# Token mixer, layer norms and two-choice routing over 64 experts

A Trainium2 kernel in Tile, and a series of changes to it. Each change is traced through the code, then its result is given.

The mixer walks 2048 tokens in four chunks of 512, computes projections, spatial gating and a scan, and a first layer norm writes `scr["h"]` while `route` and `plan` rank the experts by load and reserve table slots for them. Phase 3 runs units of at most 128 slots: four fixed experts, then five periods of 13 positions made of small experts in pairs, one big expert with two blocks, and five middle experts. Expert weights arrive in 12 pieces per expert through two slot rings of 12 and 14 tiles, tracked by `held` and `freed`, and pieces of single-expert blocks are split into high and low parts before their matmuls. `norm2` then adds the two rows per token of `scr["y"]` and normalises. Tile derives the semaphores from tile accesses, so the rings are governed by the order in which pieces are written and declared free.

## The inputs

The reference program's inputs, by name, type and shape:

~~~text
x: float32 [1, 2048, 1024]
w_in: float32 [1, 1024, 3080]
conv_w: float32 [1, 4, 1536]
a_log: float32 [1, 4]
dt_bias: float32 [1, 4]
dn_norm_w: float32 [1, 128]
sgu_ln_g: float32 [1, 512]
sgu_ln_b: float32 [1, 512]
w_spatial: float32 [1, 4, 128, 128]
b_spatial: float32 [1, 4, 128]
w_out: float32 [1, 1024, 1024]
ln1_g: float32 [1, 1024]
ln1_b: float32 [1, 1024]
w_router_group: float32 [1, 1024, 8]
b_router_group: float32 [1, 8]
w_router_expert: float32 [1, 1024, 64]
b_router_expert: float32 [1, 64]
w_gate: float32 [1, 64, 1024, 512]
w_up: float32 [1, 64, 1024, 512]
w_down: float32 [1, 64, 512, 1024]
ln2_g: float32 [1, 1024]
ln2_b: float32 [1, 1024]
~~~

## The kernel

This version passes the check below. Parts that the changes do not touch are left out, as marked.

~~~python
from contextlib import ExitStack
import numpy as np
import concourse.bass as bass
import concourse.tile as tile
from concourse import mybir
from concourse.masks import make_identity
F32 = mybir.dt.float32
FR = mybir.dt.float32r
BF = mybir.dt.bfloat16
I32 = mybir.dt.int32
U32 = mybir.dt.uint32
AF = mybir.ActivationFunctionType
OP = mybir.AluOpType
AX = mybir.AxisListType
PSUM = bass.MemoryType.PSUM
P = 128
D = 1024
S = 2048
NT = S // P
CH = 512
NCH = S // CH
TPC = CH // P
H = 4
KD = D // P
NE = 64
DE = 512
ALPHA = 2.0 ** 0.25
LN_EPS = 1e-5
RMS_EPS = 1e-6
NF, NPER, PAIR, MID = 4, 5, 6, 5
PER = PAIR + 2 + MID
LAST = NPER * (1 + MID)
UNITS = NF + NPER * PER
RING = 12, 14
NR = sum(RING)
SENT = 4096
def bc(ap, shape):
    return ap.to_broadcast(shape)
def chain(*gens):
    for g in gens:
        yield from g
class Threads:
    def __init__(self):
        self.t = 0.0
        self.side = []
    def add(self, gen, prio, delay=0):
        s = [prio, self.t + delay, gen, True]
        self.side.append(s)
        self.side.sort(key=lambda x: x[0])
        return s
    def step(self, s):
# ... lines 52 to 59 left out
    def ready(self):
        for s in self.side:
            if s[1] <= self.t:
                return s
        return None
# ... lines 65 to 73 left out
    def finish(self, *streams):
        self.until(lambda: not any(s[3] for s in (streams or self.side)))
    def until(self, cond):
        while not cond():
            s = self.ready()
            if s is None:
                s = min(self.side, key=lambda x: x[1])
            self.step(s)
class K:
    def __init__(self, tc, ins, out, scr):
        self.tc, self.nc, self.i, self.out, self.scr = tc, tc.nc, ins, out, scr
    def split(self, hi, lo, src, engine=None):
        nc = self.nc
        nc.scalar.activation(hi, src, AF.Copy)
        (engine or nc.vector).tensor_tensor(lo, src, hi.bitcast(F32), OP.subtract)
    def mm3(self, out, xh, xl, wh, wl, start, stop):
        nc = self.nc
        nc.tensor.matmul(out, xh, wh, start=start, stop=False)
        nc.tensor.matmul(out, xh, wl, start=False, stop=False)
        nc.tensor.matmul(out, xl, wh, start=False, stop=stop)
    def consts(self, pool):
        nc = self.nc
        self.ident = pool.tile([P, P], F32, name="ident")
        make_identity(nc, self.ident)
        self.half = pool.tile([P, 16], F32, name="half")
        nc.vector.memset(self.half, -0.5)
    def rpow(self, out, in_, w):
        self.nc.gpsimd.tensor_tensor(out, in_, self.half[:, :w], OP.pow)
    def mixer(self, base, keep, moe_load):
# ... lines 103 to 105 left out
        CB = 16
        NB = P // CB
        W = TPC * H
        sh = [P, TPC, H]
        WP = 1040
        right = ExitStack()
        left = ExitStack()
        def pool(ctx, name, bufs, side, space=None):
            kw = {"space": space} if space is not None else {}
            return ctx.enter_context(tc.tile_pool(name=name, bufs=bufs, side=side, reuse_waits="tile", **kw))
# ... lines 116 to 125 left out
        def prefill():
            if prefills:
                dst, src = prefills.pop()
                nc.sync.dma_start(dst.rearrange("p (a b) -> p a b", b=512), src)
        def mask(m):
            return bc(m.unsqueeze(1), hb)
        def rows(v):
            return bc(v.unsqueeze(2), hb)
        class Feed:
            def __init__(f, wp, pieces, parts, depth=2, ahead=2, width=WP):
                f.parts, f.width = parts, width
                f.wp, f.src, f.raw, f.out, f.depth, f.ahead = wp, list(pieces), [], [], depth, ahead
                f.next_load = f.next_split = f.next_get = 0
                f.limit = len(f.src)
            def load(f):
                while f.next_load < len(f.src) and f.next_load < f.next_split + f.depth:
                    ap, n, width, dst = f.src[f.next_load]
                    r = f.wp.tile([P, f.width], F32, tag="raw", bufs=f.depth, name="wr")
# ... lines 144 to 147 left out
            def split(f):
                ap, n, width, dst = f.src[f.next_split]
                if dst is None:
                    hi = f.wp.tile([P, f.width], FR, tag="hi", bufs=f.parts, name="whi")[:, :n * width].rearrange("p (k n) -> p k n", k=n)
                    lo = f.wp.tile([P, f.width], FR, tag="lo", bufs=f.parts, name="wlo")[:, :n * width].rearrange("p (k n) -> p k n", k=n)
# ... lines 153 to 158 left out
                f.load()
            def get(f):
                f.next_get += 1
                while f.next_split < min(f.limit, f.next_get + f.ahead):
                    f.split()
                return f.out.pop(0)
        GV = [(0, 4), (4, 4)]
        ORDER = list(range(16, 20)) + list(range(16))
        PART = [5, 15]
        for j in range(2):
            ORDER.insert(ORDER.index(PART[j]), 20 + j)
        def xtile():
            return (xp.tile([P, 2, CH], FR, tag="xh", name="xh"), xp.tile([P, 2, CH], FR, tag="xl", name="xl"))
        def pieces(c):
            xq = [(I["xT"][c, :, 2 * q:2 * q + 2, :], 2, CH, xtile) for q in range(4)]
            wv = [(I["w_v"][0, :, k:k + n, :], n, 260, None) for k, n in GV]
            pcs = [xq[0], wv[0], xq[1], xq[2], wv[1], xq[3]]
            pcs += [(I["w_v"][1, :, k:k + n, :], n, 260, None) for k, n in GV]
            for m in ORDER:
                pcs.append((I["w_out"][:, 2 * c + m - 20:2 * c + m - 19, :], 1, D, None) if m >= 20 else (I["w_q"][m], KD, P, None))
            return pcs
        def part_out(o, j):
            hi, lo = o.feed.get()
            nc.sync.dma_start(self.scr["w"][0][:, 2 * o.c + j, :], hi[:, 0, :].bitcast(F32))
            nc.sync.dma_start(self.scr["w"][1][:, 2 * o.c + j, :], lo[:, 0, :].bitcast(F32))
# ... lines 184 to 187 left out
        ones = cp.tile([P, P], F32, name="ones")
        nc.vector.memset(ones, 1.0)
        tri = cp.tile([P, P], F32, name="tri")
        nc.gpsimd.affine_select(tri, ones, pattern=[[1, P]], compare_op=OP.is_ge, fill=0.0,
                                base=0, channel_multiplier=-1)
        gts = cp.tile([P, P], F32, name="gts")
        nc.gpsimd.affine_select(gts, ones, pattern=[[-1, P]], compare_op=OP.is_gt, fill=0.0,
                                base=0, channel_multiplier=1)
        convw = cp.tile([P, 12, 4], F32, name="convw")
        nc.sync.dma_start(convw, I["conv_w"])
        alog = cp.tile([P, H], F32, name="alog")
        nc.sync.dma_start(alog, I["a_log"].partition_broadcast(P))
        dtb = cp.tile([P, H], F32, name="dtb")
        nc.sync.dma_start(dtb, I["dt_b"].partition_broadcast(P))
        sgg = cp.tile([P, H], F32, name="sgg")
        nc.sync.dma_start(sgg, I["sgu_g"])
        sgb = cp.tile([P, H], F32, name="sgb")
        nc.sync.dma_start(sgb, I["sgu_b"])
        dnw = cp.tile([P, 1], F32, name="dnw")
        nc.sync.dma_start(dnw, I["dn_w"])
        wsT = cp.tile(hb, F32, name="wsT")
        nc.sync.dma_start(wsT, I["w_sp"])
        cst = cp.tile(hb, F32, name="cst")
        nc.sync.dma_start(cst.rearrange("p g t -> p (g t)"), I["b_sp"].partition_broadcast(P))
        fill = bp.tile([P, CH + 3], I32, tag="pj", name="fill")[:, :CH]
        blk = {P: ones}
        hf = {}
        bm = {}
        id16 = cp.tile([P, CB, CB], F32, name="id16")
        hpos = cp.tile([P, 16], F32, name="hpos")
        carry = cp.tile([P, 12, 3], F32, name="carry")
        St = [sp.tile(hb, F32, name=f"S{z}", bufs=1) for z in range(2)]
        def setup():
            nc.gpsimd.affine_select(wsT, wsT, pattern=[[0, H], [1, P]], compare_op=OP.is_ge, fill=0.0,
                                    base=0, channel_multiplier=-1)
            nc.gpsimd.memset(fill, SENT)
            nc.vector.memset(carry, 0.0)
            nc.vector.memset(St[0], 0.0)
            nc.vector.memset(hpos, 0.5)
            for b in (16, 32, 64):
                t = cp.tile([P, P], F32, name=f"blk{b}")
                tv = t.rearrange("p (a c) -> p a c", c=b)
                nc.gpsimd.affine_select(tv, ones.rearrange("p (a c) -> p a c", c=b),
                                        pattern=[[-b, P // b], [0, b]], compare_op=OP.is_ge,
                                        fill=0.0, base=0, channel_multiplier=1)
                nc.gpsimd.affine_select(tv, tv, pattern=[[b, P // b], [0, b]], compare_op=OP.is_ge,
                                        fill=0.0, base=b - 1, channel_multiplier=-1)
                blk[b] = t
            for b in (16, 32, 64):
                t = cp.tile([P, P], F32, name=f"bm{b}")
# ... lines 238 to 240 left out
                for z in range(2):
                    hf[b, z] = cp.tile([P, 1], F32, name=f"hf{b}_{z}")
                nc.vector.tensor_reduce(hf[b, 1], t, AX.X, OP.max)
                nc.vector.tensor_scalar(hf[b, 0], hf[b, 1], -1.0, 1.0, op0=OP.mult, op1=OP.add)
            nc.gpsimd.affine_select(id16, bc(ones[:, 0:1].unsqueeze(2), [P, CB, CB]), pattern=[[1, CB], [-1, CB]],
                                    compare_op=OP.is_equal, fill=0.0, base=0, channel_multiplier=0)
            nc.scalar.activation(alog, alog, AF.Exp)
        def setup_cst():
            pr = psd.tile([P, 512], F32, tag="dn", name="prs")
            nc.tensor.matmul(pr, ones, wsT.rearrange("p g t -> p (g t)"), start=True, stop=True)
            for g in range(H):
                nc.vector.scalar_tensor_tensor(cst[:, g, :], pr[:, g * P:(g + 1) * P], sgb[:, g:g + 1], cst[:, g, :],
                                               OP.mult, OP.add)
        prefills = []
        tv = self.scr["tab"].rearrange("(p r) c -> p (r c)", p=P)
        for z in range(2):
            prefills.append((tv[:, z * 2048:(z + 1) * 2048], bc(fill.unsqueeze(1), [P, 4, 512])))
        def four(lhsT, rhs, name):
            p = psd.tile(hb, F32, tag="dn", name=name)
            for h in range(H):
                nc.tensor.matmul(p[:, h, :], lhsT(h), rhs(h), start=True, stop=True)
            return p
        def tfour(src, name):
            p = psd.tile(hb, F32, tag="dn", name=name)
            for h in range(H):
                nc.tensor.transpose(p[:, h, :], src(h), ident)
            return p
        def sumsq(pt, out4):
            sq = tp.tile(hb, F32, tag="ta", bufs=5, name="sq")
            nc.scalar.activation(sq, pt, AF.Square)
            nc.vector.tensor_reduce(out4, sq, AX.X, OP.add)
        class O:
            pass
        def xsl(t, k, s):
            return t[k // 2][:, k % 2, s]
        def xpiece(o, q):
            while len(o.xh) <= q:
                h, l = o.feed.get()
                o.xh.append(h), o.xl.append(l)
        def tokmajor(o, width, fin):
            ps = [psb.tile([P, 512], F32, tag="big", name="pz") for _ in range(TPC)]
# ... lines 282 to 292 left out
        def chmajor(o, m, fin, last=False):
# ... lines 294 to 299 left out
            ps = psb.tile([P, 512], F32, tag="big", name="pm")
# ... lines 301 to 307 left out
        def conv(o, m, out):
            def fin(ps):
                pj = bp.tile([P, CH + 3], F32, tag="pj", name="pj")
# ... lines 311 to 318 left out
        def start(c):
            o = O()
            o.c, o.tiles = c, 0
            o.xh, o.xl, o.late, o.feed = [], [], None, feed
            feed.limit = (c + 1) * 30
            return o
        def main_a(o, prev, side, done):
            if prev is not None:
                done(prev.vp)
            o.ba = sp.tile([P, TPC, 8], F32, tag="ba", name="ba", bufs=1)
            o.vg = [bp.tile([P, 512], F32, tag="kv", name="vg", bufs=5) for _ in range(TPC)]
            def fin0(t, ps):
                nc.vector.tensor_copy(o.ba[:, t, :], ps[:, :8])
                nc.scalar.activation(o.vg[t][:, :252], ps[:, 8:260], AF.Gelu_apprx_tanh)
            def fin1(t, ps):
                nc.scalar.activation(o.vg[t][:, 252:], ps[:, :260], AF.Gelu_apprx_tanh)
            def finu(h):
                return lambda ps: nc.scalar.activation(o.uT[:, h, :], ps, AF.Gelu_apprx_tanh)
# ... lines 337 to 343 left out
            o.uT = bp.tile([P, H, CH], F32, tag="G", name="uT", bufs=1)
# ... lines 345 to 349 left out
        def main_b(o, prev, side, done):
# ... lines 351 to 353 left out
            for h in range(H):
# ... lines 355 to 357 left out
                ks.append(bp.tile([P, CH], F32, tag="kv", name="kT", bufs=5))
# ... lines 359 to 362 left out
            for h in range(H):
# ... lines 364 to 366 left out
                v = bp.tile([P, CH], F32, tag="kv", name="vT", bufs=5)
# ... lines 368 to 371 left out
            o.qT = [fp.tile([P, CH], F32, tag="qT", name="qT") for _ in range(H)]
# ... lines 373 to 378 left out
            o.zT = fp.tile([P, H, CH], F32, tag="zT", name="zT", bufs=1)
            def finz(h):
                def f(ps):
                    nc.scalar.activation(o.zT[:, h, :], ps, AF.Silu)
                    nc.vector.tensor_scalar(o.zT[:, h, :], o.zT[:, h, :], dnw, None, op0=OP.mult)
                return f
# ... lines 385 to 387 left out
        def gate_norm(o):
            o.mv, o.rs = [], []
            for t in range(TPC):
                mv = sp.tile([P, H, 2], F32, tag="mv", bufs=4, name="mv")
                for g in range(H):
                    st = sp.tile([P, 6], F32, tag="st", name="st")
                    nc.vector.bn_stats(st, o.vg[t][:, g * P:(g + 1) * P])
                    nc.vector.bn_aggr(mv[:, g, :], st)
                rs = sp.tile([P, H], F32, tag="rs", bufs=4, name="rs")
# ... lines 397 to 406 left out
        def gating(o):
            for t in range(TPC):
                pm = four(lambda g: o.vg[t][:, g * P:(g + 1) * P], lambda g: wsT[:, g, :], "pmx")
                yt = tp.tile(hb, F32, tag="ta", bufs=5, name="yts")
# ... lines 411 to 415 left out
        def gates(o):
            ba = o.ba
            g3 = sp.tile(sh, F32, tag="g3", name="g3", bufs=1)
            ab = sp.tile(sh, F32, tag="gab", name="gab", bufs=1)
            mx = sp.tile(sh, F32, tag="gmx", name="gmx", bufs=1)
            be = sp.tile(sh, F32, tag="be", name="be", bufs=1)
            bsq = o.bsq = sp.tile(sh, F32, tag="bsq", name="bsq", bufs=1)
# ... lines 423 to 435 left out
            pg = psd.tile([P, 512], F32, tag="dn", name="pg")
# ... lines 437 to 439 left out
            o.eg = sp.tile([P, 3, TPC, H], F32, tag="eg", name="eg")
# ... lines 441 to 443 left out
            for t in range(TPC):
                gm = tp.tile(hb, F32, tag="ta", bufs=5, name="gm")
# ... lines 446 to 448 left out
            for t in range(TPC):
                yield from scanned(o, t)
                pd = psd.tile([P, 512], F32, tag="dn", name="pd")
                nc.tensor.matmul(pd, gts, gms[t].rearrange("p h i -> p (h i)"), start=True, stop=True)
                d = fp.tile(hb, F32, tag="dec", name="dec")
# ... lines 454 to 457 left out
                yield 860, 0
        def blocks(d):
            return d.rearrange("w b r s -> (b r) w s")
        def scanned(o, t):
            while o.prev is not None and o.prev.tiles <= t:
                yield 0, 500
        def after(s):
            while s[3]:
                yield 0, 500
        def ktrans(o, ks):
            o.kt = [fp.tile(hb, F32, tag="kt", name="kt") for _ in range(TPC)]
            rk = o.rk = sp.tile(sh, F32, tag="rk", name="rk", bufs=1)
# ... lines 470 to 475 left out
        def kprep(o):
            o.ktT = []
            G = o.G = bp.tile([P, TPC, H, P], F32, tag="G", name="G", bufs=1)
            Gc = sp.tile([P, W, CB], F32, tag="Gc", name="Gc", bufs=1)
# ... lines 480 to 489 left out
            for t in range(TPC):
                p2 = tfour(lambda h: o.kt[t][:, h, :], "p2")
                kT = fp.tile(hb, F32, tag="ktT", name="ktT")
# ... lines 493 to 495 left out
            for t in range(TPC):
# ... lines 497 to 499 left out
                gd = tp.tile(hb, F32, tag="ta", bufs=5, name="gd")
# ... lines 501 to 505 left out
            L = sp.tile([P, CB, CB], F32, tag="L", name="L", bufs=1)
            nc.sync.dma_start(L, self.scr["blk"][0].rearrange("w b r s -> (w b) r s"))
            o.L = L
        def merge(o):
            yield 0, 5000
            Tt = sp.tile([P, CB, CB], F32, tag="Tt", name="Tt", bufs=1)
            nc.vector.tensor_copy(Tt, id16)
            pr = sp.tile([P, CB, CB], F32, tag="pr", name="pr", bufs=1)
# ... lines 514 to 517 left out
            Ti = sp.tile([P, CB, CB], F32, tag="L", name="Ti", bufs=1)
# ... lines 519 to 524 left out
            for z in range(2):
                d = sp.tile([P, W, CB], F32, tag=("Gc", "pr")[z], name=f"xy{z}", bufs=1)
# ... lines 527 to 530 left out
            def expand(m, c, b):
                nc.vector.tensor_tensor(m.rearrange("p h (n s) -> p h n s", s=b), bc(c.unsqueeze(2), [P, H, P // b, b]),
                                        bc(blk[b].rearrange("p (n s) -> p n s", s=b).unsqueeze(1), [P, H, P // b, b]), OP.mult)
            def bmask(t, b):
                B = bp.tile(hb, F32, tag="B", name="B", bufs=3)
                nc.gpsimd.tensor_tensor(B, o.G[:, t], mask(bm[b]), OP.mult)
                return B
            def narrow(lhsT, rhs, b, name):
                p = psd.tile([P, 512], F32, tag="dn", name=name)[:, :H * b].rearrange("p (h s) -> p h s", s=b)
                for h in range(H):
                    nc.tensor.matmul(p[:, h, :], lhsT[:, h, :], rhs[:, h, :], start=True, stop=True)
                return p
            def steps(t):
                X, Yc = (c[:, t * H:(t + 1) * H, :] for c in XYc)
                B = bmask(t, CB)
                Y = bp.tile(hb, F32, tag="Y", name="Y", bufs=TPC)
                expand(Y, Yc, CB)
                yield 0
                for b in (16, 32, 64):
                    p1 = narrow(B, X, b, "pq")
                    Q = bp.tile([P, H, P // 2], F32, tag="Q", name="Q")[:, :, :b]
# ... lines 552 to 554 left out
                    if b < 64:
                        B = bmask(t, 2 * b)
                        N = bp.tile([P, H, 2 * b], F32, tag=f"X{2 * b}", name="X", bufs=TPC)
                    else:
                        N = o.T[t]
                    nc.vector.tensor_scalar(N[:, :, :b], X, hf[b, 0], None, op0=OP.mult)
                    nc.vector.scalar_tensor_tensor(N[:, :, b:], X, hf[b, 1], p2, OP.mult, OP.subtract)
                    X = N
                    if b == 16:
                        o.T.append(fp.tile(hb, F32, tag="T", name="T"))
# ... lines 565 to 579 left out
        def vprep(o, vs):
            o.vb = []
            for t in range(TPC):
                pt = tfour(lambda h: vs[h][:, t * P:(t + 1) * P], "ptv")
                v = fp.tile(hb, F32, tag="vb", name="vb")
                nc.vector.tensor_tensor(v, pt, rows(o.bsq[:, t, :]), OP.mult)
                o.vb.append(v)
                yield 440, 500
        def qprep(o):
            o.rq = rq = sp.tile([P, TPC, H], F32, tag="rq", name="rq")
# ... lines 590 to 596 left out
            o.rq2 = sp.tile([P, TPC, H], F32, tag="rq2", name="rq2")
            nc.vector.tensor_tensor(o.rq2, rq, rq, OP.mult)
        def attn(o):
            o.at = []
            for t in range(TPC):
                tsl = slice(t * P, (t + 1) * P)
                pa = four(lambda h: o.ktT[t][:, h, :], lambda h: o.qT[h][:, tsl], "pa")
                nc.vector.tensor_tensor(o.dec[t], pa, o.dec[t], OP.mult)
                o.at.append(o.dec[t])
                yield 870, 0
        def scan(o):
            o.outs = []
            def out(t, y, ro):
# ... lines 610 to 613 left out
                yt = tp.tile(hb, F32, tag="ta", bufs=5, name="ytd")
# ... lines 615 to 617 left out
            for t in range(TPC):
# ... lines 619 to 621 left out
                R = tp.tile(hb, F32, tag="R", bufs=1, name="R")
# ... lines 623 to 627 left out
                y = tp.tile(hb, F32, tag="o", name="o")
                nc.vector.tensor_tensor(y, po, rows(o.eg[:, 0, t, :]), OP.mult)
                pv = four(lambda h: o.T[t][:, h, :], lambda h: R[:, h, :], "pv")
                V = tp.tile(hb, F32, tag="V", bufs=1, name="V")
# ... lines 632 to 640 left out
                ro = sp.tile([P, H], F32, tag="ro", name="ro")
# ... lines 642 to 669 left out
        g1 = cp2.tile([P, D], F32, name="g1")
        nc.sync.dma_start(g1, I["ln1_g"].partition_broadcast(P))
        b1 = cp2.tile([P, D], F32, name="b1")
        nc.sync.dma_start(b1, I["ln1_b"].partition_broadcast(P))
        wr = cp2.tile([P, KD, 72], F32, name="wr")
        nc.sync.dma_start(wr, I["w_r"])
        br = cp2.tile([P, 72], F32, name="br")
        nc.sync.dma_start(br, I["b_r"].partition_broadcast(P))
        io64 = cp2.tile([P, NE], F32, name="io64")
        nc.gpsimd.iota(io64, pattern=[[1, NE]], base=0, channel_multiplier=0, allow_small_or_imprecise_dtypes=True)
        rec = cp2.tile([P, NT, 2, 4], I32, name="rec")
# ... lines 681 to 684 left out
        onesb = cp2.tile([P, P], BF, name="onesb")
        nc.vector.memset(onesb, 1.0)
        lts = cp2.tile([P, P], BF, name="lts")
        nc.gpsimd.affine_select(lts, onesb, pattern=[[1, P]], compare_op=OP.is_gt, fill=0.0,
                                base=0, channel_multiplier=-1)
        eacc = cp2.tile([P, NE], BF, name="eacc")
# ... lines 691 to 693 left out
        def ytile(kp, n):
            return lambda: (yp.tile([P, 2, CH], FR, tag="yh", name="yh").rearrange("p a (b n) -> p (a b) n", n=n),
                            yp.tile([P, 2, CH], FR, tag="yl", name="yl").rearrange("p a (b n) -> p (a b) n", n=n))
        units = [(c, 0, TPC) for c in range(NCH - 1)] + [(NCH - 1, 0, 2), (NCH - 1, 2, 1), (NCH - 1, 3, 1)]
        KEPT = NCH - 2
        pcs = []
        for c, t0, nt in units:
            kp = 1024 // (nt * P)
            pcs += [(self.scr["yT"][c, :, k:k + kp, t0 * P:(t0 + nt) * P], kp, nt * P, ytile(kp, nt * P)) for k in range(0, KD, kp)]
        feed = Feed(wp2, pcs, 0, ahead=0, width=1024)
        wq, kept = [], {}
        def wload():
            if not todo:
                return
            u, z, k = todo.pop(0)
            q = [wpool.tile([P, 2, 512], FR, tag=f"w{j}{'' if u < KEPT else (z, k)}", bufs=3 if u < KEPT else 1, name=f"wo{j}") for j in range(2)]
            for j in range(2):
                nc.sync.dma_start(q[j].bitcast(F32), self.scr["w"][j][:, k:k + 2, z * 512:(z + 1) * 512])
            if u == KEPT:
                kept[z, k] = q
            wq.append(q)
        todo = [(u, z, k) for u in range(KEPT + 1) for z in range(2) for k in range(0, KD, 2)]
        def wget():
            q = wq.pop(0)
            if todo and (todo[0][0] < KEPT or kept):
                wload()
            return q
        NXR, rows_of = 6, []
        keep["ring"] = {i: [] for i in range(NF)}
        loads = [lambda i=n // 12, k=n % 12: keep["ring"][i].append(self.load1(i, k)) for n in range(NR)]
        def main_c(o, side):
            c, t0, nt = o.unit
            kp = 1024 // (nt * P)
            o.xr, o.ln, o.done, yy = [], 0, 0, []
            o.st = sp2.tile([P, TPC, 2, 6], F32, tag="st", name="st2")
            def residual(t):
                rows_of.append((o, t))
                if len(rows_of) > NXR:
                    v, z = rows_of[-1 - NXR]
                    run.until(lambda: v.done > z)
                tt = c * TPC + t0 + t
                o.xr.append(bp2.tile([P, D], F32, tag="xr", bufs=NXR, name="xr"))
                nc.sync.dma_start(o.xr[t], I["x"][tt * P:(tt + 1) * P, :])
            for z in range(2):
                ps = [psb.tile([P, 512], F32, tag="big", name="po2") for _ in range(nt)]
                for k in range(KD):
                    if z == 0 and k % kp == 0:
                        yy.append(feed.get())
                    if k % 2 == 0:
                        w = kept[z, k] if o.last else wget()
                    if z == 0 and k < min(nt, 2):
                        residual(k)
                    if z == 0 and k >= KD - 2:
                        for t in range(k - KD + 4, nt, 2):
                            residual(t)
                    for t in range(nt):
                        yh, yl = (v[:, k % kp, t * P:(t + 1) * P] for v in yy[k // kp])
                        self.mm3(ps[t], yh, yl, w[0][:, k % 2, :], w[1][:, k % 2, :], k == 0, k == KD - 1)
                        yield 650
                    if z == 1 and (k + 1) % kp == 0 and feed.next_split < len(pcs):
                        feed.split()
                    if u >= KEPT and len(loads) > RING[1]:
                        loads.pop(0)()
                    if z == 1 and k < nt:
                        nc.vector.bn_stats(o.st[:, k, 0, :], o.xr[k][:, :512])
                zz = slice(z * 512, (z + 1) * 512)
                for t in range(nt):
                    nc.vector.scalar_tensor_tensor(o.xr[t][:, zz], o.xr[t][:, zz], ALPHA, ps[t], OP.mult, OP.add)
            side(norm(o), 1)
            bc = side(logits(o), 2, 13000)
            o.rt = side(chain(after(bc), *([after(o.before.rt)] if o.before is not None else []), route(o)), 3)
        def norm(o):
            c, t0, nt = o.unit
            mv = sp2.tile([P, TPC, 2], F32, tag="mv", name="mv2")
            rs = sp2.tile([P, 2, TPC], F32, tag="rs", name="rs2")
# ... lines 769 to 782 left out
            for t in range(nt + 1):
                if t < nt:
                    nc.scalar.activation(o.xr[t], o.xr[t], AF.Identity, bias=rs[:, 1, t:t + 1], scale=rs[:, 0, t:t + 1])
                if t > 0:
                    xr = o.xr[t - 1]
                    nc.vector.tensor_tensor(xr, xr, g1, OP.mult)
                    (nc.gpsimd if t % 2 else nc.vector).tensor_tensor(xr, xr, b1, OP.add)
                    o.ln = t
                yield 0, 500
        def logits(o):
            c, t0, nt = o.unit
            t0 += c * TPC
            o.pl = psd.tile([P, TPC, 72], F32, tag="dn", name="pl")
            for t, xr in enumerate(o.xr):
                while o.ln <= t:
                    yield 0, 5500
                hT = bp2.tile([P, KD, P], F32, tag="hT0", name="hTw")
                for z in range(2):
                    pt = tfour(lambda k: xr[:, (4 * z + k) * P:(4 * z + k + 1) * P], "pt")
                    nc.scalar.activation(hT[:, 4 * z:4 * z + 4, :], pt, AF.Copy)
                yield 880, 2500
                (nc.scalar if o.last else nc.sync).dma_start(self.scr["h"][(t0 + t) * P:(t0 + t + 1) * P, :], xr)
                o.done = t + 1
                for k in range(KD):
                    nc.tensor.matmul(o.pl[:, t, :], hT[:, k, :], wr[:, k, :], start=k == 0, stop=k == KD - 1)
                yield 1000, 0
        def route(o):
            c, t0, nt = o.unit
            lg = sp2.tile([P, TPC, 72], F32, tag="lg", name="lg")[:, :nt]
            nc.vector.tensor_tensor(lg, o.pl[:, :nt], bc(br.unsqueeze(1), [P, nt, 72]), OP.add)
            yield from self.route(c * TPC + t0, lg, sp2, psd, io64, rec, onesb, lts, eacc, scat)
        prev.sc = run.add(chain(attn(prev), scan(prev)), 0)
# ... lines 815 to 818 left out
        for _ in range(TPC + 1):
            run.step(prev.sc)
        for u, unit in enumerate(units):
            o = O()
            o.unit, o.before, o.last = unit, before, u > KEPT
# ... lines 824 to 835 left out
        moe_load()
        while loads:
            loads.pop(0)()
        run.finish()
        self.plan(keep, cp2, psd, plan, onesb, eacc)
        psall.close()
    def plan_consts(self, keep, cp):
        nc = self.nc
        per = [P, NPER, PER]
        c = {}
        def iota(name, shape, pattern, base, mult, sl=None, dt=F32):
            if name not in c:
                c[name] = cp.tile(shape, dt, name="p" + name)
            nc.gpsimd.iota(c[name] if sl is None else c[name][:, :, sl], pattern=pattern, base=base,
                           channel_multiplier=mult, allow_small_or_imprecise_dtypes=True)
        big = slice(PAIR, PAIR + 2)
        iota("rank", per, [[PAIR, NPER], [1, PAIR]], LAST, 0, slice(0, PAIR))
        iota("rank", per, [[1, NPER], [0, 2]], 0, 0, big)
        iota("rank", per, [[MID, NPER], [1, MID]], NPER, 0, slice(PAIR + 2, PER))
        iota("base", per, [[0, NPER], [0, PER]], 0, NE)
        iota("base", per, [[0, NPER], [0, 1]], P * NE, NE, slice(PAIR + 1, PAIR + 2))
        nc.gpsimd.iota(keep["rows"][:, :NF], pattern=[[1, NF]], base=0, channel_multiplier=NE)
        iota("ecol", [NE, P], [[0, P]], 0, 1, dt=BF)
        iota("tie", [P, NE], [[1, NE]], 0, 0)
        iota("tiec", [NE, 1], [[0, 1]], 0, 1)
        nc.vector.tensor_scalar(c["tie"][:, :NF], c["tie"][:, :NF], 1e6, None, op0=OP.add)
        nc.vector.tensor_scalar(c["tiec"][:NF], c["tiec"][:NF], 1e6, None, op0=OP.add)
        return c
    def plan(self, keep, cp, psd, c, onesb, eacc):
        nc = self.nc
        LB = UNITS - NF
        pc = psd.tile([P, NE], F32, tag="dn", name="pc")
        nc.tensor.matmul(pc, onesb, eacc, start=True, stop=True)
        pcc = psd.tile([NE, 1], F32, tag="dn", name="pcc")
        nc.tensor.matmul(pcc, eacc, onesb[:, 0:1], start=True, stop=True)
        key, kc = cp.tile([P, NE], F32, name="pkey"), cp.tile([NE, 1], F32, name="kc")
        nc.vector.scalar_tensor_tensor(kc, pcc, float(NE), c["tiec"], OP.mult, OP.subtract)
        nc.vector.scalar_tensor_tensor(key, pc, float(NE), c["tie"], OP.mult, OP.subtract)
        more = cp.tile([NE, NE], BF, name="more")
        nc.vector.tensor_scalar(more, key[:NE], kc, None, op0=OP.is_lt)
        prc = psd.tile([NE, 1], F32, tag="dn", name="prc")
        nc.tensor.matmul(prc, more, onesb[:NE, 0:1], start=True, stop=True)
        prr = psd.tile([P, NE], F32, tag="dn", name="prr")
        nc.tensor.matmul(prr, onesb[:NE], more, start=True, stop=True)
        rank, hit = cp.tile([NE, 1], F32, name="rank"), cp.tile([NE, LB], BF, name="phit")
        nc.vector.tensor_copy(rank, prc)
        flat = "p a b -> p (a b)"
        nc.vector.tensor_scalar(hit, c["rank"][:NE].rearrange(flat), rank, None, op0=OP.is_equal)
        pp = psd.tile([P, LB], F32, tag="dn", name="pperm")
        nc.tensor.matmul(pp, c["ecol"], hit, start=True, stop=True)
        nc.vector.tensor_copy(keep["perm"], pp[0:1, :])
        rows = keep["rows"][:, NF:].rearrange("p (a b) -> p a b", b=PER)
        nc.vector.tensor_tensor(rows, pp.rearrange("p (a b) -> p a b", b=PER), c["base"], OP.add)
        h = P // 2
        nc.vector.tensor_scalar(rows[h:, :, 0:PAIR:2], rows[h:, :, 1:PAIR:2], -h * NE, None, op0=OP.add)
        cap, t, ov = keep["cap"], cp.tile([P, NE], F32, name="ptmp"), keep["ov"]
        nb = cp.tile([P, NE], I32, name="nb")
        nc.vector.tensor_scalar(t, prr, float(NPER), float(P), op0=OP.is_lt, op1=OP.mult)
        nc.vector.tensor_scalar(cap, prr, float(LAST), -float(h), op0=OP.is_ge, op1=OP.mult)
        nc.vector.tensor_tensor(cap, cap, t, OP.add)
        nc.vector.memset(cap[:, :NF], 0.0)
        nc.vector.tensor_scalar(cap, cap, float(P), None, op0=OP.add)
        nc.vector.tensor_tensor(t, pc, cap, OP.subtract)
# ... lines 899 to 901 left out
        n = cp.tile([P, 1], F32, name="nov")
        nc.vector.tensor_reduce(n, ov, AX.X, OP.add)
        nc.vector.tensor_copy(keep["n"], n)
    def route(self, t0, lg, sp, psd, io64, rec, onesb, lts, eacc, scat):
        tc, nc = self.tc, self.nc
        T = lg.shape[1]
        def s3(n, tag, dt=F32):
            return sp.tile([P, TPC, n], dt, tag=tag, name=tag)[:, :T]
# ... lines 910 to 942 left out
        E = sp.tile([P, TPC, 2, NE], F32, tag="E", name="E")[:, :T]
        EB = s3(64, "EB", BF)
# ... lines 945 to 948 left out
        pp = psd.tile([P, T, NE], F32, tag="dn", name="pp2")
# ... lines 950 to 971 left out
        row = sp.tile([P, TPC, 2], I32, tag="row", bufs=6, name="row")[:, :T]
# ... lines 973 to 987 left out
    def phase3(self, ctx, keep, gb):
        tc, nc, I = self.tc, self.nc, self.i
        LEAD = 3
        NX = 3
        NL = 33
        NU = 6
        cp = ctx.enter_context(tc.tile_pool(name="p3c", bufs=1))
        wp = ctx.enter_context(tc.tile_pool(name="p3w", bufs=LEAD + 1))
        tp = ctx.enter_context(tc.tile_pool(name="p3t", bufs=2))
        ps_g = ctx.enter_context(tc.tile_pool(name="p3pg", bufs=4, space=PSUM))
        ps_d = ctx.enter_context(tc.tile_pool(name="p3pd", bufs=2, space=PSUM))
        ps_t = ctx.enter_context(tc.tile_pool(name="p3pt", bufs=2, space=PSUM))
        ident = self.ident
        XG = [cp.tile([P, D], F32, name=f"XG{z}") for z in range(NX)]
        for z in range(NX):
            nc.vector.memset(XG[z], 0.0)
        tix = cp.tile([P, UNITS + NU, 4], I32, name="tix")
        lists = [cp.tile([P, NL + 1, 13], I32, name=f"lists{z}") for z in range(2)]
        scatters = []
        def ioff(ap):
            return bass.IndirectOffsetOnAxis(ap=ap.bitcast(U32), axis=0)
        def table(i, rows):
            nc.gpsimd.indirect_dma_start(out=tix[:, i, :], out_offset=None, in_=self.scr["tab"], in_offset=ioff(rows),
                                         bounds_check=S * NE - 1, oob_is_err=False)
        def further():
            ov = keep["ov"]
            cum = [cp.tile([P, NE], F32, name=f"cum{z}") for z in range(2)]
# ... lines 1015 to 1020 left out
            el = cp.tile([P, NL + 1], F32, name="el")
            bl = cp.tile([P, NL + 1], F32, name="bl")
            bb = cp.tile([P, NL + 1], F32, name="bb")
            li = cp.tile([P, NL + 1], F32, name="li")
            nc.gpsimd.iota(li, pattern=[[1, NL + 1]], base=0, channel_multiplier=0, allow_small_or_imprecise_dtypes=True)
            io = cp.tile([P, NE], F32, name="io")
            nc.gpsimd.iota(io, pattern=[[1, NE]], base=0, channel_multiplier=0, allow_small_or_imprecise_dtypes=True)
            for z in range(0, NL + 1, 8):
                n = min(8, NL + 1 - z)
                zz = slice(z, z + n)
                t = tp.tile([P, 512], F32, tag="lt", name="lt", bufs=1).rearrange("p (l e) -> p l e", e=NE)[:, :n]
# ... lines 1032 to 1041 left out
            pt64 = cp.tile([P, 1], F32, name="pt64")
            nc.gpsimd.iota(pt64, pattern=[[0, 1]], base=0, channel_multiplier=NE, allow_small_or_imprecise_dtypes=True)
            nc.vector.scalar_tensor_tensor(bl, bl, float(NE), bc(pt64, [P, NL + 1]), OP.mult, OP.add)
            wrow = cp.tile([P, 12], F32, name="wrow")
# ... lines 1046 to 1049 left out
            nc.vector.scalar_tensor_tensor(lists[0][:, :, :12], bc(el.unsqueeze(2), [P, NL + 1, 12]), float(P * 12),
                                           bc(wrow.unsqueeze(1), [P, NL + 1, 12]), OP.mult, OP.add)
            nc.vector.memset(tix[:, UNITS:, :], SENT)
        we = I["w_e"].rearrange("e p k n -> (e p k) n")
        def load1(i, k):
            if i < NF:
                return self.load1(i, k)
            r = self.piece()
            if i < UNITS:
                if k == 0:
                    expert[i] = nc.values_load(keep["perm"][0:1, i - NF:i - NF + 1], engines=[mybir.EngineType.SP],
                                               min_val=0, max_val=NE - 1)
                nc.sync.dma_start(r, I["w_e"][bass.ds(expert[i], 1), :, k, :].rearrange("a p n -> (a p) n"))
            else:
                nc.gpsimd.indirect_dma_start(out=r, out_offset=None, in_=we, in_offset=ioff(lists[0][:, i - UNITS, k:k + 1]),
                                             bounds_check=NE * P * 12 - 1, oob_is_err=False)
            return r
# ... lines 1067 to 1069 left out
        def run(lo, hi, ring):
            blocks, todo = [], []
            for i in range(lo, hi):
                j = (i - NF) % PER if NF <= i < UNITS else PER
                if j < PAIR and j % 2:
# ... lines 1075 to 1077 left out
                g.two = j < PAIR
                g.units = [i, i + 1] if g.two else [i]
                again = j == PAIR + 1
                g.keeps = j == PAIR
                g.idx = tix[:, i, :]
                g.ws = blocks[-1].ws if again else [list(ring.get(u, ())) for u in g.units]
                if not again:
                    todo += [(g, s, k) for k in range(len(g.ws[0]), 12) for s in range(len(g.units))]
                g.x = XG[len(blocks) % NX]
                g.n = len(blocks)
                blocks.append(g)
            queue = []
            for n in range(len(blocks) + 1):
                for k in range(KD):
                    if n and 4 <= k and not blocks[n - 1].two:
                        queue.append((blocks[n - 1], KD + k - 4))
                    if n < len(blocks) and not blocks[n].two:
                        queue.append((blocks[n], k))
            def loads():
                while todo and self.room() is not None:
                    g, s, k = todo.pop(0)
                    g.ws[s].append(load1(g.units[s], k))
            def used(g, s, k):
                if not g.keeps:
                    self.freed.add(g.ws[s][k].name)
                loads()
            def ahead(n=LEAD):
                while queue and len(waiting) < n and len(queue[0][0].ws[0]) > queue[0][1]:
                    g, k = queue.pop(0)
                    hi_, lo_ = wp.tile([P, D], FR, tag="hi", name="ehi"), wp.tile([P, D], FR, tag="lo", name="elo")
                    self.split(hi_, lo_, g.ws[0][k])
                    waiting.append((hi_, lo_))
                    used(g, 0, k)
            waiting = []
            def part():
                ahead(1)
                p = waiting.pop(0)
                ahead()
                return p
            def after(g, n):
                n += g.n
                return blocks[n] if n < len(blocks) else None
            def slots(g):
                if g is not None:
                    i = g.i
                    table(i, keep["rows"][:, i:i + 1] if i < UNITS else lists[0][:, i - UNITS, 12:13])
            def rows(g):
                if g is not None:
                    nc.gpsimd.indirect_dma_start(out=g.x, out_offset=None, in_=self.scr["h"],
                                                 in_offset=ioff(g.idx[:, 0:1]), bounds_check=S - 1, oob_is_err=False)
            def transp(g):
                if g is None:
                    return
                if g.two:
                    g.xT = tp.tile([P, KD, P], F32, tag="xh", name="exT")
                else:
                    g.xh = tp.tile([P, KD, P], FR, tag="xh", name="exh")
                    g.xl = tp.tile([P, KD, P], FR, tag="xl", name="exl")
                for z in range(2):
                    pt = ps_t.tile([P, 4, P], F32, tag="tr", name="ept")
# ... lines 1138 to 1144 left out
            def residual(g):
                if g is not None:
                    g.f = tp.tile([P, D], F32, tag="f", name="f", bufs=3)
                    nc.scalar.activation(g.f, g.x, AF.Identity, scale=g.idx[:, 3:4].bitcast(F32))
            H2 = P // 2
            two = [slice(0, H2), slice(H2, P)]
            def gate_up(g, k):
                if k == 0:
                    g.pg = ps_g.tile([P, DE], F32, tag="gu", name="pg3")
                    g.pu = ps_g.tile([P, DE], F32, tag="gu", name="pu3")
# ... lines 1155 to 1165 left out
            def hidden(g):
                g.sg = tp.tile([P, DE], F32, tag="sg", name="sg")
                nc.scalar.activation(g.sg, g.pg, AF.Silu)
                nc.vector.tensor_tensor(g.sg, g.sg, g.pu, OP.mult)
            def hidden_t(g):
                if g is None:
                    return
                pt = ps_t.tile([P, 4, P], F32, tag="tr", name="hpt")
                for k in range(4):
                    nc.tensor.transpose(pt[:, k, :], g.sg[:, k * P:(k + 1) * P], ident)
                if g.two:
                    g.hT = tp.tile([P, 4, P], F32, tag="hT0", name="hTw")
                    nc.scalar.activation(g.hT, pt, AF.Copy)
                else:
                    g.hT = [tp.tile([P, 4, P], FR, tag=f"hT{z}", name=f"hT{z}") for z in range(2)]
                    self.split(*g.hT, pt)
                g.pd = [ps_d.tile([P, 512], F32, tag="dn", name="epd") for _ in range(2)]
# ... lines 1183 to 1261 left out
    def norm2(self, ctx, g2, b2):
        tc, nc, I = self.tc, self.nc, self.i
        yp = ctx.enter_context(tc.tile_pool(name="p4y", bufs=NT))
        sp = ctx.enter_context(tc.tile_pool(name="p4s", bufs=4))
        y = self.scr["y"].rearrange("(t j) d -> t j d", j=2)
        def load(t):
            f = yp.tile([P, 2, D], F32, tag="y", name="y4")
            nc.sync.dma_start(f, y[t * P:(t + 1) * P])
            return f
        def add(eng, t):
            if t < NT:
                eng.tensor_tensor(todo[t][:, 0, :], todo[t][:, 0, :], todo[t][:, 1, :], OP.add)
        def stats(t, f):
# ... lines 1275 to 1277 left out
            st, rs = sp.tile([P, 2, 6], F32, tag="st", name="st4"), sp.tile([P, 2], F32, tag="rs", name="rs4")
            for z in range(2):
                nc.vector.bn_stats(st[:, z, :], o[:, z * 512:(z + 1) * 512])
            mv = sp.tile([P, 2], F32, tag="mv", name="mv4")
# ... lines 1282 to 1285 left out
        def apply(t, f, mv, rs):
            if t < NT - 2:
                nc.vector.scalar_tensor_tensor(rs[:, 1:2], mv[:, 0:1], -1.0, rs[:, 0:1], OP.mult, OP.mult)
                nc.scalar.activation(f[:, 1, :], f[:, 0, :], AF.Identity, bias=rs[:, 1:2], scale=rs[:, 0:1])
# ... lines 1290 to 1310 left out
    def run(self):
        tc = self.tc
        with ExitStack() as ctx:
            cp = ctx.enter_context(tc.tile_pool(name="base", bufs=1, side="left"))
            self.consts(cp)
            keep = {"perm": cp.tile([1, UNITS - NF], I32, name="perm"), "rows": cp.tile([P, UNITS], I32, name="rows"),
                    "ov": cp.tile([P, NE], F32, name="ov"), "cap": cp.tile([P, NE], F32, name="cap"),
                    "n": cp.tile([P, 1], I32, name="n")}
            ring = ExitStack()
            self.rp, self.held, self.freed = [], [[], []], set()
            with ExitStack() as base:
                with tc.manual_schedule():
                    self.mixer(base, keep, lambda: self.ring(ring))
            with ExitStack() as c4:
                p4 = c4.enter_context(tc.tile_pool(name="p4c", bufs=1))
                gb = [p4.tile([P, D], F32, name=n) for n in ("g2", "b2")]
                with ExitStack() as c3:
                    self.phase3(c3, keep, gb)
                ring.close()
                self.norm2(c4, *gb)
    def ring(self, ctx):
        n = len(self.rp)
        self.rp.append(ctx.enter_context(self.tc.tile_pool(name=f"p3r{n}", bufs=RING[n], side="right", reuse_waits="tile")))
    def room(self):
        for n, h in enumerate(self.held):
            if len(h) < RING[n] or h[0] in self.freed:
                return n
    def piece(self):
        n = self.room()
        h = self.held[n]
        if len(h) == RING[n]:
            self.freed.discard(h.pop(0))
        t = self.rp[n].tile([P, D], F32, tag="raw", name="er")
        h.append(t.name)
        return t
    def load1(self, i, k):
        r = self.piece()
        self.nc.sync.dma_start(r, self.i["w_e"][i, :, k, :])
        return r
# ... lines 1350 to 1375 left out
_IN_ORDER = ["x", "xT", "w_q", "w_v", "conv_w", "w_sp", "b_sp", "sgu_g", "sgu_b", "dn_w", "a_log", "dt_b", "w_out",
             "ln1_g", "ln1_b", "ln2_g", "ln2_b", "w_r", "b_r", "w_e"]
def kernel(**inputs):
# ... lines 1379 to 1382 left out
    ins = {k: nc.dram_tensor("in_" + k, v.shape, F32, kind="ExternalInput").ap() for k, v in arrays.items()}
    out = nc.dram_tensor("out_0", (S, D), F32, kind="ExternalOutput").ap()
# ... lines 1385 to 1395 left out
~~~

## The check

Each version is built for the chip and then run in the instruction-level simulator with its race detector on. The run must end, and the outputs must be finite and agree with the reference within bounds. A version can fail by a data race (a PSUM bank conflict among them), a semaphore race, a deadlock, NaN or inf, wrong values, a read of memory that it has not written, or a refusal by the build. The simulator fills memory that was never written with NaN and refuses most reads of bytes that still belong to an earlier tile. Tile gives a tile its slot at its first write; tiles of one tag take their slots in the order in which the code first writes them, while other ready work may be reordered; a deadlock over slots is found when the kernel is built.

## Change 1, to the kernel above

~~~diff
--- before.py
+++ after.py
@@ -27,13 +27,24 @@
 ALPHA = 2.0 ** 0.25
 LN_EPS = 1e-5
 RMS_EPS = 1e-6
-NF, NPER, PAIR, MID = 4, 5, 6, 5
-PER = PAIR + 2 + MID
+NF, NPER, PLACES = 4, 5, "ppppBbppmmmmm"
+PER = len(PLACES)
+PAIR, MID = PLACES.count("p"), PLACES.count("m")
 LAST = NPER * (1 + MID)
 UNITS = NF + NPER * PER
 RING = 12, 14
 NR = sum(RING)
 SENT = 4096
+def places():
+    at = [z for z in range(PER) if z == 0 or PLACES[z] != PLACES[z - 1]]
+    return list(zip(at, at[1:] + [PER]))
+def in_use(n):
+    for i in range(n + 1):
+        for k in range(KD):
+            if i and 4 <= k:
+                yield i - 1, KD + k - 4
+            if i < n:
+                yield i, k
 def bc(ap, shape):
     return ap.to_broadcast(shape)
 def chain(*gens):
@@ -720,7 +731,7 @@
             return q
         NXR, rows_of = 6, []
         keep["ring"] = {i: [] for i in range(NF)}
-        loads = [lambda i=n // 12, k=n % 12: keep["ring"][i].append(self.load1(i, k)) for n in range(NR)]
+        loads = [lambda i=i, k=k: keep["ring"][i].append(self.load1(i, k)) for i, k in list(in_use(NF))[:NR]]
         def main_c(o, side):
             c, t0, nt = o.unit
             kp = 1024 // (nt * P)
@@ -848,12 +859,16 @@
                 c[name] = cp.tile(shape, dt, name="p" + name)
             nc.gpsimd.iota(c[name] if sl is None else c[name][:, :, sl], pattern=pattern, base=base,
                            channel_multiplier=mult, allow_small_or_imprecise_dtypes=True)
-        big = slice(PAIR, PAIR + 2)
-        iota("rank", per, [[PAIR, NPER], [1, PAIR]], LAST, 0, slice(0, PAIR))
-        iota("rank", per, [[1, NPER], [0, 2]], 0, 0, big)
-        iota("rank", per, [[MID, NPER], [1, MID]], NPER, 0, slice(PAIR + 2, PER))
+        for a, b in places():
+            kind, nth = PLACES[a], PLACES[:a].count(PLACES[a])
+            if kind in "pm":
+                n, first = (PAIR, LAST) if kind == "p" else (MID, NPER)
+                iota("rank", per, [[n, NPER], [1, b - a]], first + nth, 0, slice(a, b))
+            else:
+                iota("rank", per, [[1, NPER], [0, 1]], 0, 0, slice(a, b))
         iota("base", per, [[0, NPER], [0, PER]], 0, NE)
-        iota("base", per, [[0, NPER], [0, 1]], P * NE, NE, slice(PAIR + 1, PAIR + 2))
+        z = PLACES.index("b")
+        iota("base", per, [[0, NPER], [0, 1]], P * NE, NE, slice(z, z + 1))
         nc.gpsimd.iota(keep["rows"][:, :NF], pattern=[[1, NF]], base=0, channel_multiplier=NE)
         iota("ecol", [NE, P], [[0, P]], 0, 1, dt=BF)
         iota("tie", [P, NE], [[1, NE]], 0, 0)
@@ -887,7 +902,9 @@
         rows = keep["rows"][:, NF:].rearrange("p (a b) -> p a b", b=PER)
         nc.vector.tensor_tensor(rows, pp.rearrange("p (a b) -> p a b", b=PER), c["base"], OP.add)
         h = P // 2
-        nc.vector.tensor_scalar(rows[h:, :, 0:PAIR:2], rows[h:, :, 1:PAIR:2], -h * NE, None, op0=OP.add)
+        for a, b in places():
+            if PLACES[a] == "p":
+                nc.vector.tensor_scalar(rows[h:, :, a:b:2], rows[h:, :, a + 1:b:2], -h * NE, None, op0=OP.add)
         cap, t, ov = keep["cap"], cp.tile([P, NE], F32, name="ptmp"), keep["ov"]
         nb = cp.tile([P, NE], I32, name="nb")
         nc.vector.tensor_scalar(t, prr, float(NPER), float(P), op0=OP.is_lt, op1=OP.mult)
@@ -1070,29 +1087,27 @@
         def run(lo, hi, ring):
             blocks, todo = [], []
             for i in range(lo, hi):
-                j = (i - NF) % PER if NF <= i < UNITS else PER
-                if j < PAIR and j % 2:
+                j = PLACES[(i - NF) % PER] if NF <= i < UNITS else "m"
+                if j == "p" and PLACES[:(i - NF) % PER].count("p") % 2:
                     continue
                 g = Block()
                 g.i = i
-                g.two = j < PAIR
+                g.two = j == "p"
                 g.units = [i, i + 1] if g.two else [i]
-                again = j == PAIR + 1
-                g.keeps = j == PAIR
+                g.again = j == "b"
+                g.keeps = j == "B"
                 g.idx = tix[:, i, :]
-                g.ws = blocks[-1].ws if again else [list(ring.get(u, ())) for u in g.units]
-                if not again:
-                    todo += [(g, s, k) for k in range(len(g.ws[0]), 12) for s in range(len(g.units))]
+                g.ws = blocks[-1].ws if g.again else [list(ring.get(u, ())) for u in g.units]
                 g.x = XG[len(blocks) % NX]
                 g.n = len(blocks)
                 blocks.append(g)
             queue = []
-            for n in range(len(blocks) + 1):
-                for k in range(KD):
-                    if n and 4 <= k and not blocks[n - 1].two:
-                        queue.append((blocks[n - 1], KD + k - 4))
-                    if n < len(blocks) and not blocks[n].two:
-                        queue.append((blocks[n], k))
+            for n, k in in_use(len(blocks)):
+                g = blocks[n]
+                if not g.two:
+                    queue.append((g, k))
+                if not g.again and k >= len(g.ws[0]):
+                    todo += [(g, s, k) for s in range(len(g.units))]
             def loads():
                 while todo and self.room() is not None:
                     g, s, k = todo.pop(0)
~~~

The change replaces the fixed unit layout with the string `PLACES`, which puts the `B`/`b` units between pairs, and makes weight pieces load in the order `in_use` yields. Two things are to be checked: whether each position's `rank`, `base`, `rows` and block kind in `run` agree under the new layout, and whether `room` always finds a slot for the next piece that `queue` needs.

`places()` gives the runs (0,4), (4,5), (5,6), (6,8) and (8,13). The pair runs start at `first + nth`, 30 and 34, and step by 6 per period, covering ranks 30 to 59 once. The `m` run covers 5 to 29, and positions 4 and 5 share ranks 0 to 4. The `P * NE` offset sits on position 5, the `b`. `plan` folds positions 1, 3 and 7 into the upper halves of 0, 2 and 6, and `run` skips 1, 3 and 7, where 1, 3 and 5 earlier `p` are counted. `blocks[-1]` at `b` is the `B` block, so all parts agree.

The 26 early loads are unit 0 whole, unit 1 pieces 0 to 8 and unit 2 pieces 0 to 4; `todo` continues in the same order. Each list in `held` is thus in order of use. Only `B` pieces outlive their first use, until `b` reads them. That span covers at most 4 + 4 × 3 = 16 loads, fewer than 26, so two unfreed heads cannot block the next needed piece.

Verdict: it passes the check.

Result: the version passed the check.

## Change 2, on top of change 1

~~~diff
--- before.py
+++ after.py
@@ -1087,8 +1087,8 @@
         def run(lo, hi, ring):
             blocks, todo = [], []
             for i in range(lo, hi):
-                j = PLACES[(i - NF) % PER] if NF <= i < UNITS else "m"
-                if j == "p" and PLACES[:(i - NF) % PER].count("p") % 2:
+                j = (i - NF) % PER if NF <= i < UNITS else PER
+                if j < PAIR and j % 2:
                     continue
                 g = Block()
                 g.i = i
~~~

The change computes `j` in `run` as a numeric position again and skips odd positions below `PAIR`, leaving the later lines as they are. Two things are to be checked: whether `g.two`, `g.again` and `g.keeps` get their right values from `j == "p"`, `j == "b"` and `j == "B"`, and whether the skipped positions are exactly the second units of pairs in `PLACES`.

`j` is now an integer from 0 to 12, or `PER`, while `g.two = j == "p"`, `g.again = j == "b"` and `g.keeps = j == "B"` compare it with letters. All three are False in every block. Positions 0, 2 and 6 run with one expert's weights, although `plan` put the partner's slots in `rows[h:, :, a:b:2]`. That gives wrong but finite values, seen only when the outputs are compared after the run.

`if j < PAIR and j % 2:` skips 1, 3 and 5. In `PLACES` 1 and 3 are second units, but 5 is `b`, and the second unit at 7 is kept. Position 5 carries the `P * NE` offset: slots 128 to 255 of the experts ranked 0 to 4, the busiest outside the four fixed ones. No block calls `slots` for them, and `cap` is 128 + 128 = 256 there, so `pc` minus `cap` does not count them as overflow.

Where such an expert has more than 128 assignments, the rows of `self.scr["y"]` for those in slots 128 to 255 are never written. `norm2` reads every row with `nc.sync.dma_start(f, y[t * P:(t + 1) * P])` and meets their NaN fill before any comparison.

Verdict: it produces NaN or inf.

Result: the version produced NaN or inf.

~~~text
NonfiniteError: scr_y_59 has 13312 nan elements, 5.078125%
~~~

## Change 3, on top of change 1

~~~diff
--- before.py
+++ after.py
@@ -859,16 +859,12 @@
                 c[name] = cp.tile(shape, dt, name="p" + name)
             nc.gpsimd.iota(c[name] if sl is None else c[name][:, :, sl], pattern=pattern, base=base,
                            channel_multiplier=mult, allow_small_or_imprecise_dtypes=True)
-        for a, b in places():
-            kind, nth = PLACES[a], PLACES[:a].count(PLACES[a])
-            if kind in "pm":
-                n, first = (PAIR, LAST) if kind == "p" else (MID, NPER)
-                iota("rank", per, [[n, NPER], [1, b - a]], first + nth, 0, slice(a, b))
-            else:
-                iota("rank", per, [[1, NPER], [0, 1]], 0, 0, slice(a, b))
+        big = slice(PAIR, PAIR + 2)
+        iota("rank", per, [[PAIR, NPER], [1, PAIR]], LAST, 0, slice(0, PAIR))
+        iota("rank", per, [[1, NPER], [0, 2]], 0, 0, big)
+        iota("rank", per, [[MID, NPER], [1, MID]], NPER, 0, slice(PAIR + 2, PER))
         iota("base", per, [[0, NPER], [0, PER]], 0, NE)
-        z = PLACES.index("b")
-        iota("base", per, [[0, NPER], [0, 1]], P * NE, NE, slice(z, z + 1))
+        iota("base", per, [[0, NPER], [0, 1]], P * NE, NE, slice(PAIR + 1, PAIR + 2))
         nc.gpsimd.iota(keep["rows"][:, :NF], pattern=[[1, NF]], base=0, channel_multiplier=NE)
         iota("ecol", [NE, P], [[0, P]], 0, 1, dt=BF)
         iota("tie", [P, NE], [[1, NE]], 0, 0)
~~~

The change makes `plan_consts` fill `rank` and `base` by fixed slices, pairs first, then the two big places, then the middle ones. Two things are to be checked: whether every position's `rank` matches the kind that `PLACES` gives it in `run`, and whether the `P * NE` offset in `base` falls on the position of `b`, whose block reuses `blocks[-1].ws`.

`PLACES` makes positions 4 and 5 `B` and `b`, and 6 and 7 a pair. The fixed slices give 0 to 5 the pair ranks and `big`, positions 6 and 7, ranks 0 to 4. So the block at 5 runs the expert of rank 35 + 6a, in period a, with `blocks[-1].ws`, the weights of rank 34 + 6a. Those results are wrong but finite, and only the final comparison looks at them.

The `P * NE` offset falls on position 7, not on `b`. `plan` still treats (6,8) as a pair run and writes `rows[h:, :, 6]` from position 7 less `h * NE`. Partitions 0 to 63 of that block hold slots 0 to 63 of a big expert, and partitions 64 to 127 hold p + 64, slots 128 to 191. `run` skips position 7 itself.

Slots 64 to 127 of the five busiest ranked experts therefore have no block, while the mean load is 4096 / 64 = 64. Their `cap` is 256, so they are not overflow. Their rows of `self.scr["y"]` stay unwritten, and `load` in `norm2` reads NaN there before outputs are compared.

Verdict: it produces NaN or inf.

Result: the version produced NaN or inf.

~~~text
NonfiniteError: scr_y_59 has 9216 nan elements, 3.515625%
~~~

## Change 4, on top of change 1

~~~diff
--- before.py
+++ after.py
@@ -731,7 +731,7 @@
             return q
         NXR, rows_of = 6, []
         keep["ring"] = {i: [] for i in range(NF)}
-        loads = [lambda i=i, k=k: keep["ring"][i].append(self.load1(i, k)) for i, k in list(in_use(NF))[:NR]]
+        loads = [lambda i=n // 12, k=n % 12: keep["ring"][i].append(self.load1(i, k)) for n in range(NR)]
         def main_c(o, side):
             c, t0, nt = o.unit
             kp = 1024 // (nt * P)
~~~

The change makes the `NR` early weight loads go unit by unit, twelve pieces each, while phase 3 keeps the `in_use` order for its own loads. Two things are to be checked: whether `room` finds a freed head in `held` whenever the next piece in `queue` is still unloaded, and whether `todo` completes each `g.ws` list from its preloaded pieces with every index in place.

`n // 12` and `n % 12` load units 0 and 1 whole and pieces 0 and 1 of unit 2. `room` puts unit 0 in `held[0]` and the other 14 in `held[1]`. Before unit 2 starts, `queue` uses 8 + 4 + 8 = 20 pieces, each the head of its list, so 20 loads follow: unit 2 pieces 2 to 11, unit 3 pieces 0 to 7, and one piece for each expert of the first pair.

Pieces (2,0) and (2,1) are used while (1,8) to (1,11) still stand before them. Until (1,11) is used, `queue` asks only for units 1 and 2, all loaded; then `loads` takes three slots at once. Later pieces enter in order of use, and a kept `B` piece spans at most 16 loads against 26 slots, so a head is free when needed.

`run` copies the preloaded lists, of lengths 12, 12, 2 and 0, and evaluates `k >= len(g.ws[0])` before any call of `loads`. `todo` holds 2 to 11 for unit 2 and 0 to 11 for unit 3 in rising `k`, so `append` puts piece `k` at index `k`.

Verdict: it passes the check.

Result: the version passed the check.
